# A change to a kernel

A Trainium2 kernel in Tile for eight cores. Each change is traced through the code before it is run; then its result is given, and at the end why.

## The inputs

From the reference program:

~~~python
D_MODEL = 2048
BATCH = 1
SEQ = 512
DEPTH = 1
CHUNK = 64
D_MIX = D_MODEL
SB_HEADS = 8
SB_HEAD_DIM = 128
SB_WIDTH = SB_HEADS * SB_HEAD_DIM
SB_BLOCK = 128
SG_GROUPS = 8
SG_WIDTH = D_MIX - SB_WIDTH
SG_GROUP_DIM = SG_WIDTH // SG_GROUPS
SG_BLOCK = 128
IN_WIDTH = 3 * SB_WIDTH + 2 * SG_WIDTH
PEER_HEADS = 8
PEER_N_KEYS = 128
PEER_N_EXPERTS = PEER_N_KEYS * PEER_N_KEYS
PEER_KEY_DIM = 128
PEER_TOPK = 16
PEER_TOKEN_BLOCK = 128
RMS_EPS = 1e-6
kernel_name = 'hybrid_stickbreak_gmlp_peer'
_drawn_inputs = setup_float32
def setup_float32(seed: int = 0) -> dict:
    key = jax.random.key(0)
    ks = jax.random.split(key, 16)
    f32 = jnp.float32
    nrm = lambda k, shape, scale: jax.random.normal(k, shape, f32) * scale
    gain = lambda k, shape: 1.0 + 0.02 * jax.random.normal(k, shape, f32)
    return {
        'x': jax.random.normal(ks[0], (BATCH, SEQ, D_MODEL), f32),
        'norm_mix': gain(ks[1], (DEPTH, D_MODEL)),
        'w_in': nrm(ks[2], (DEPTH, D_MODEL, IN_WIDTH), D_MODEL ** -0.5),
        'q_norm': gain(ks[3], (DEPTH, SB_HEAD_DIM)),
        'k_norm': gain(ks[4], (DEPTH, SB_HEAD_DIM)),
        'sg_norm': gain(ks[5], (DEPTH, SG_GROUPS, SG_GROUP_DIM)),
        'sg_w': nrm(ks[6], (DEPTH, SG_GROUPS, SG_BLOCK, SG_BLOCK), SG_BLOCK ** -0.5),
        'sg_b': 1.0 + 0.1 * jax.random.normal(ks[7], (DEPTH, SG_GROUPS, SG_BLOCK), f32),
        'out_norm_sb': gain(ks[8], (DEPTH, SB_WIDTH)),
        'out_norm_sg': gain(ks[9], (DEPTH, SG_WIDTH)),
        'w_out': nrm(ks[10], (DEPTH, D_MIX, D_MODEL), D_MIX ** -0.5),
        'norm_ffn': gain(ks[11], (DEPTH, D_MODEL)),
        'peer_w_query': nrm(ks[12], (DEPTH, D_MODEL, PEER_HEADS * 2 * PEER_KEY_DIM), D_MODEL ** -0.5),
        'peer_sub_keys': nrm(ks[13], (DEPTH, 2, PEER_N_KEYS, PEER_KEY_DIM), PEER_KEY_DIM ** -0.5),
        'peer_u': nrm(ks[14], (DEPTH, PEER_N_EXPERTS, D_MODEL), D_MODEL ** -0.5),
        'peer_v': nrm(ks[15], (DEPTH, PEER_N_EXPERTS, D_MODEL), PEER_HEADS ** -0.5),
    }
def setup_float32(seed=0):
    import zlib
    import numpy as np
    out = dict(_drawn_inputs(seed))
    spreads = {}
    factors = {'q_norm': 5.451,
     'k_norm': 5.368,
     'sg_norm': 4.2,
     'out_norm_sb': 3.449,
     'out_norm_sg': 3.451,
     'norm_ffn': 3.034}
    for name, (base, spread) in spreads.items():
        noise = np.random.default_rng([zlib.crc32(name.encode()), seed]).standard_normal(out[name].shape)
        drawn = base * np.exp(spread * noise) if base else spread * noise
        out[name] = __import__('jax').numpy.asarray(drawn.astype(out[name].dtype))
    for name, factor in factors.items():
        out[name] = (out[name] * factor).astype(out[name].dtype)
    return out
def setup_inputs():
    return {k: jnp.asarray(v).astype(jnp.bfloat16) for k, v in setup_float32(0).items()}
~~~

## The kernel

This version passes the check below. Parts that the changes do not touch are left out, as marked.

~~~python
from contextlib import ExitStack
import concourse.bass as bass
from concourse import mybir
from concourse.masks import make_identity
BF = mybir.dt.bfloat16
F32 = mybir.dt.float32
U32 = mybir.dt.uint32
AF = mybir.ActivationFunctionType
ALU = mybir.AluOpType
AX = mybir.AxisListType
GROUPS = [list(range(8))]
EPS = 1e-6
NEG = -3.0e38
KB = 1024
# ... lines 15 to 29 left out
def kernel(tc, ins, outs):
    nc = tc.nc
    out = outs[0]
    with ExitStack() as es:
        const = es.enter_context(tc.sbuf_pool(name="const", bufs=1))
        uvp = es.enter_context(tc.sbuf_pool(name="uvp", bufs=20))
        ph = es.enter_context(tc.sbuf_pool(name="ph", bufs=1))
# ... lines 37 to 45 left out
        def tpf(name):
            return pst.tile([128, 512], F32, name=name, tag="tp")
        def utp(name):
            return psu.tile([128, 1024], BF, name=name, tag="utp")
        def sm(shape, name, dt=F32):
            return small.tile(shape, dt, name=name, tag=name)
# ... lines 52 to 59 left out
        for c in range(4):
            w_c = ph.tile([128, 4, 640], BF, name=f"win{c}", offset=40 * KB + c * 5 * KB)
            win.append(w_c)
# ... lines 63 to 71 left out
        for s_ in (4, 3, 2):
            for c in range(4):
                load_w(c, s_)
# ... lines 75 to 87 left out
        def load_u(g, eng=None):
            us = uvp.tile([128, 2048], BF, name="us", tag="uv")
            (eng or nc.sync).dma_start(out=us[:], in_=ins["peer_u"][0, g * 128:(g + 1) * 128, :])
            return us
# ... lines 92 to 100 left out
        identf = const.tile([128, 128], F32, name="identf")
        make_identity(nc, identf[:])
        ones = const.tile([128, 128], BF, name="ones")
        nc.gpsimd.memset(ones[:], 1.0)
        onesf = const.tile([128, 128], F32, name="onesf")
        nc.gpsimd.memset(onesf[:], 1.0)
        negones = const.tile([128, 128], BF, name="negones")
        nc.gpsimd.memset(negones[:], -1.0)
        negtri = const.tile([128, 128], BF, name="negtri")
        nc.gpsimd.affine_select(out=negtri[:], in_=negones[:], pattern=[[-1, 128]], compare_op=ALU.is_ge,
                                fill=0.0, base=0, channel_multiplier=1)
# ... lines 112 to 114 left out
        nc.gpsimd.affine_select(out=maskneg[:], in_=zeros[:], pattern=[[1, 128]], compare_op=ALU.is_gt,
                                fill=-30000.0, base=0, channel_multiplier=-1)
# ... lines 117 to 119 left out
        nc.gpsimd.iota(iota[:], pattern=[[1, 128], [0, 16]], base=0, channel_multiplier=0,
                       allow_small_or_imprecise_dtypes=True)
        iota16 = const.tile([128, 16, 64], BF, name="iota16")
        nc.gpsimd.iota(iota16[:], pattern=[[1, 16], [0, 64]], base=0, channel_multiplier=0,
                       allow_small_or_imprecise_dtypes=True)
        nc.scalar.preload_act_table_set("natural_log_exp_and_others")
        def rstd_act(dst, src, scale):
            nc.scalar.activation(dst, src, AF.Ln, scale=scale, bias=eps[:, 0:1])
            nc.scalar.activation(dst, dst, AF.Exp, scale=-0.5)
# ... lines 129 to 131 left out
        def sumhilo(dst, allv, o=512, n=4):
            v = allv[:, :, o:o + 2 * n].rearrange("p r (h t) -> p t h r", h=2)
            nc.vector.tensor_reduce(out=dst, in_=v, axis=AX.XY, op=ALU.add)
        wP = tpf("wP")
        for _ in range(7):
# ... lines 137 to 141 left out
        ssx = sm([128, 16], "ssx")
        rsx = sm([128, 4], "rsx")
        junk = ph.tile([128, 512], BF, name="junk", offset=20 * KB)
        junk2 = ph.tile([128, 512], BF, name="junk2", offset=22 * KB)
        hT = ph.tile([128, 16, 512], BF, name="hT", offset=24 * KB)
        qP = big("qP")
        kP = big("kP")
        def xtr(c):
            for t in range(4):
                acc = ssx[:, c * 4 + t:c * 4 + t + 1]
                if t % 2 == 0:
                    nc.vector.scalar_tensor_tensor(out=junk2[:], in0=xt[c][:, t, :], scalar=1.0, in1=xt[c][:, t, :],
                                                   op0=ALU.mult, op1=ALU.mult, accum_out=acc)
                else:
                    nc.scalar.activation(junk[:], xt[c][:, t, :], AF.Square, accum_out=acc)
            for e in range(2):
# ... lines 158 to 162 left out
                for k in range(2):
                    kt = c * 4 + e * 2 + k
                    if e == 0:
                        nc.vector.tensor_scalar(out=hT[:, kt, :], in0=tp[:, k * 512:(k + 1) * 512],
                                                scalar1=gmix[:, kt:kt + 1], scalar2=None, op0=ALU.mult)
                    else:
                        nc.scalar.activation(hT[:, kt, :], tp[:, k * 512:(k + 1) * 512], AF.Copy,
                                             scale=gmix[:, kt:kt + 1])
        def xmm(c, s_, p):
            for k in range(4):
                kt = c * 4 + k
                nc.tensor.matmul(p[:], win[c][:, k, s_ * 128:(s_ + 1) * 128], hT[:, kt, :], start=kt == 0, stop=kt == 15)
# ... lines 175 to 180 left out
        nc.vector.tensor_reduce(out=rsx[:], in_=ssx[:].rearrange("p (c t) -> p t c", c=4), axis=AX.X, op=ALU.add)
        rstd_act(rsx[:], rsx[:], 1.0 / 2048)
        def bcast_rows(dst, col, n, pool, name):
            p = tpf(name + "P")
            for t in range(n):
                dg = pool(f"{name}dg{t}")
                nc.vector.tensor_scalar(out=dg[:], in0=identf[:], scalar1=col[:, t:t + 1], scalar2=None, op0=ALU.mult)
                nc.tensor.matmul(p[:, t * 128:(t + 1) * 128], onesf[:], dg[:], start=True, stop=True)
            nc.vector.tensor_copy(dst, p[:, 0:n * 128])
# ... lines 190 to 192 left out
        ust = [load_u(0), load_u(1)]
        for h in (1, 0):
            w = uvp.tile([128, 8, 256], BF, name="wo", tag="uv")
            nc.sync.dma_start(out=w[:], in_=ins["w_out"][0, h * 1024:(h + 1) * 1024, :].rearrange("(k p) c -> p k c", p=128))
            wo.insert(0, w)
        for h in range(2):
# ... lines 199 to 205 stand in the diff
            for _ in range(n):
                i = fills[0]
                if i >= 32:
                    break
                fills[0] += 1
                g, hf = i // 2, i % 2
                if hf == 0:
                    ut.append(uvp.tile([128, 16, 128], BF, name="ut", tag="uv"))
                if extra and i % 3 == 2:
                    tp = psb.tile([128, 1024], BF, name=f"ut{g}{hf}", tag="big")
                else:
                    tp = utp(f"ut{g}{hf}")
                for k in range(8):
                    kt = hf * 8 + k
                    nc.tensor.transpose(tp[:, k * 128:(k + 1) * 128], ust[g][:, kt * 128:(kt + 1) * 128], ident[:])
                got.append((tp, ut[g][:, hf * 8:(hf + 1) * 8, :].rearrange("p k e -> p (k e)"), hf))
            return got
        def fill_cp(got, engs):
            for (tp, dst, hf), e in zip(got, engs):
                if e == "A":
                    nc.scalar.copy(dst, tp[:])
                else:
                    nc.vector.tensor_copy(dst, tp[:])
        def fill(engs, extra=False):
            for e in engs:
                fill_cp(fill_mm(1, extra), e)
        def wcol(kt, s, n=1):
            return win[kt // 4][:, kt % 4, s * 128:(s + n) * 128]
        with tc.sbuf_pool(name="att", bufs=1) as att:
            def projT(s_, name):
                p = big(name)
                for kt in range(16):
                    nc.tensor.matmul(p[:], wcol(kt, s_), hT[:, kt, :], start=kt == 0, stop=kt == 15)
                return p
            def projt(s_, name, ts=(0, 1, 2, 3), p=None):
                p = p or big(name)
                for t in ts:
                    for kt in range(16):
                        nc.tensor.matmul(p[:, t * 128:(t + 1) * 128], hT[:, kt, t * 128:(t + 1) * 128], wcol(kt, s_),
                                         start=kt == 0, stop=kt == 15)
                return p
            rbx = ph.tile([128, 512], F32, name="rbx", offset=17 * KB)
            bcast_rows(rbx[:], rsx, 4, lambda nm: att.tile([128, 128], F32, name=nm, tag="dgx", bufs=4), "rbx")
            gpq = utp("gpq")
            nc.tensor.transpose(gpq[:, 0:2], prowq[0:2, :], ident[0:2, 0:2])
            gP = projt(4, "gP", (0, 1))
            qx = ph.tile([128, 512], F32, name="qx", offset=12 * KB)
            kx = ph.tile([128, 512], F32, name="kx", offset=14 * KB)
            qsq = att.tile([128, 512], BF, name="qsq")
            ksq = att.tile([128, 512], BF, name="ksq")
            nc.vector.tensor_tensor(out=qx[:], in0=qP[:], in1=rbx[:], op=ALU.mult)
            nc.scalar.activation(qsq[:], qx[:], AF.Square)
            nc.vector.tensor_tensor(out=kx[:], in0=kP[:], in1=rbx[:], op=ALU.mult)
# ... lines 259 to 261 left out
            nc.vector.tensor_scalar(out=gqk[:, 0:1], in0=gqk[:, 0:1], scalar1=128.0 ** -0.5, scalar2=None, op0=ALU.mult)
            qms = tpf("qms")
            nc.tensor.matmul(qms[:], ones[:], qsq[:], start=True, stop=True)
            projt(4, "gP", (2,), gP)
            kms = psu.tile([128, 512], F32, name="kms", tag="utp")
            nc.tensor.matmul(kms[:], ones[:], ksq[:], start=True, stop=True)
            projt(4, "gP", (3,), gP)
            def qk2(qx_, ms, gain, name):
                rs = att.tile([128, 512], F32, name="qkrs", bufs=2)
                rstd_act(rs[:], ms[:], 1.0 / 128)
                dst = att.tile([128, 512], F32, name=name + "n")
                nc.vector.scalar_tensor_tensor(out=dst[:], in0=qx_[:], scalar=gain, in1=rs[:],
                                               op0=ALU.mult, op1=ALU.mult)
# ... lines 275 to 281 stand in the diff
            zv = [z0[:, 0:512], z13[:, 0:384], z2[:, 0:256], z13[:, 384:512]]
            grp = [(z13, 512), (z0, 512), (z2, 256)]
            for j in (3, 1, 0, 2):
# ... lines 285 to 291 stand in the diff
            nc.tensor.transpose(gp2[:, 128:256], sgw[:], ident[:])
            nc.tensor.transpose(gp2[:, 256:384], skey[:, 0, :], ident[:])
            nc.tensor.transpose(gp2[:, 384:512], skey[:, 1, :], ident[:])
# ... lines 295 to 301 stand in the diff
            def nabs(i):
                z_, n = grp[i]
                ab[i] = ph.tile([128, n], F32, name=f"ab{i}", offset=i * 2 * KB)
                nc.scalar.activation(ab[i][:], z_[:, 0:n], AF.Abs)
                nc.scalar.activation(ab[i][:], ab[i][:], AF.Exp, scale=-1.0)
                nc.scalar.activation(ab[i][:], ab[i][:], AF.Ln, bias=1.0)
            def softp(i):
                z_, n = grp[i]
                f = ph.tile([128, n], F32, name=f"sp{i}", offset=6 * KB + i * 2 * KB)
                nc.vector.scalar_tensor_tensor(out=f[:], in0=z_[:, 0:n], scalar=0.0, in1=ab[i][:],
                                               op0=ALU.max, op1=ALU.add)
                sph[i] = att.tile([128, n], BF, name=f"sph{i}")
                spl[i] = att.tile([128, n], BF, name=f"spl{i}")
                nc.vector.tensor_copy(sph[i][:], f[:])
# ... lines 316 to 375 stand in the diff
                                           in1=bB[:, 0:128].unsqueeze(1).to_broadcast([128, 4, 128]),
                                           op0=ALU.mult, op1=ALU.add)
            nc.vector.tensor_tensor(out=ysg[:], in0=ysg[:], in1=uT[:], op=ALU.mult)
            def pay_y(src, gain, name):
                pay = att.tile([128, 520], BF, name=name + "pay")
                sq = att.tile([128, 512], BF, name=name + "ysq")
                if name == "sg":
                    nc.gpsimd.tensor_tensor(out=sq[:], in0=src, in1=src, op=ALU.mult)
                else:
                    nc.scalar.activation(sq[:], src, AF.Square)
                nc.vector.tensor_scalar(out=pay[:, 0:512], in0=src, scalar1=gain, scalar2=None, op0=ALU.mult)
                return pay, sq
            def pay_ss(pay, sq, name):
                sp = tpf(name + "ss")
                for t in range(4):
# ... lines 391 to 401 stand in the diff
            ysg_all = ph.tile([128, 8, 520], BF, name="sgall", offset=60 * KB)
# ... lines 403 to 413 stand in the diff
                rstd_act(rs[:], rs[:], 1.0 / 1024)
                return rs
            rs_sg = ystat(ysg_all, "rssg")
            xP = []
            x1t = ph.tile([128, 4, 256], F32, name="x1t", offset=24 * KB)
            for t in range(4):
                p = big(f"xP{t}")
                xP.append(p)
                for r in range(8):
                    nc.tensor.matmul(p[:, 0:256], ysg_all[:, r, t * 128:(t + 1) * 128], wo[1][:, r, :],
# ... lines 424 to 429 stand in the diff
            xgs = [None] * 4
            def x1_mm(t):
                p = xP[t]
                for r in range(8):
                    nc.tensor.matmul(p[:, 256:512], ysb_all[:, r, t * 128:(t + 1) * 128], wo[0][:, r, :],
                                     start=r == 0, stop=r == 7)
            def x1_el(t):
                x1f = ph.tile([128, 256], F32, name=f"x1f{t}", offset=28 * KB + t * KB)
                nc.vector.scalar_tensor_tensor(out=x1f[:], in0=xP[t][:, 256:512], scalar=rs_sb[:, t:t + 1],
                                               in1=x1t[:, t, :], op0=ALU.mult, op1=ALU.add)
                xg = ph.tile([128, 256], BF, name=f"xg{t}", offset=32 * KB + t * 512)
                nc.vector.tensor_tensor(out=xg[:], in0=x1f[:], in1=bB[:, 128:384], op=ALU.mult)
                xgs[t] = xg
                jk = ph.tile([128, 256], BF, name=f"jk{t}", offset=34 * KB + t * 512)
                nc.scalar.activation(jk[:], x1f[:], AF.Square, accum_out=ss2[:, t:t + 1])
                nc.scalar.copy(x1[:, t, :], x1f[:])
            h2p = [tpb("h2p0"), utp("h2p1")]
            h2pay = []
            def x1_tr(t):
                hf, i = t // 2, t % 2
                for j in range(2):
                    nc.tensor.transpose(h2p[hf][:, j * 256 + i * 128:j * 256 + (i + 1) * 128],
                                        xgs[t][:, j * 128:(j + 1) * 128], ident[:])
            def x1_pay(hf):
                pay = ph.tile([128, 516], BF, name=f"h2pay{hf}", offset=36 * KB + hf * 2 * KB)
                hilo(pay, ss2[:, 2 * hf:2 * hf + 2], 512, 2)
                nc.vector.tensor_copy(pay[:, 0:512], h2p[hf][:, 0:512])
                h2pay.append(pay)
# ... lines 458 to 471 left out
            h2 = [ph.tile([128, 8, 516], BF, name=f"h2{hf}", offset=hf * 8256) for hf in range(2)]
            with tc.collective(replica_groups=GROUPS, shared_outs=[h[:] for h in h2], sems=2) as cc:
                inc = [cc.remote_dma_broadcast_einops(h2[hf][:], h2pay[hf][:], remote_sem=cc.sems[hf],
                                                      repeat="R p f -> S p R f") for hf in range(2)]
                for hf in range(2):
                    cc.wait_inc(cc.sems[hf], inc[hf], acquire=[h2[hf][:]])
            fill("VAVAV", True)
        kts = [(r, j) for r in range(8) for j in range(2)]
        h2s = ph.tile([128, 16, 512], BF, name="h2s", offset=60 * KB)
        with tc.sbuf_pool(name="gb", bufs=1) as gb:
            qa = [big("qa0"), big("qa1")]
            rs2 = sm([128, 4], "rs2")
            def h2stat(hf):
                hs = slice(2 * hf, 2 * hf + 2)
                sumhilo(rs2[:, hs], h2[hf], 512, 2)
                rstd_act(rs2[:, hs], rs2[:, hs], 1.0 / 2048)
                rb = gb.tile([128, 256], BF, name=f"rb{hf}")
                return hs, rb
            def qmm(hf, m):
                for i, (r, j) in enumerate(kts):
                    nc.tensor.matmul(qa[m][:, hf * 256:(hf + 1) * 256], wq[(2 * r + j) // 8][:, (2 * r + j) % 8, m * 128:(m + 1) * 128],
# ... lines 493 to 499 stand in the diff
            qlo = [ph.tile([128, 512], BF, name=f"qlo{m}", offset=58 * KB + m * KB) for m in range(2)]
            qsq = [ph.tile([128, 512], BF, name=f"qsq{m}", offset=21 * KB + m * KB) for m in range(2)]
# ... lines 502 to 535 stand in the diff
            sP = [big("s1P"), big("s2P")]
            def score(m):
                for t in range(4):
# ... lines 539 to 560 stand in the diff
                for t in range(4):
                    s_in = sP[m][:, t * 128:(t + 1) * 128]
                    wk = gb.tile([128, 128], F32, name="wk", bufs=2)
                    nc.vector.max(out=tv[:, m, t, 0:8], in_=s_in)
                    nc.vector.match_replace(out=wk[:], in_to_replace=tv[:, m, t, 0:8], in_values=s_in, imm_value=NEG)
# ... lines 566 to 568 left out
            tib = gb.tile([128, 2, 64], BF, name="tib")
            nc.vector.tensor_copy(tib[:], ti[:].rearrange("p m t k -> p m (t k)"))
            cand = ph.tile([128, 4, 16, 16], F32, name="cand", offset=16896)
            nc.vector.tensor_tensor(out=cand[:], in0=tv[:, 0, :, :].unsqueeze(3).to_broadcast([128, 4, 16, 16]),
                                    in1=tv[:, 1, :, :].unsqueeze(2).to_broadcast([128, 4, 16, 16]), op=ALU.add)
            cv = gb.tile([128, 4, 16], F32, name="cv")
            ci = gb.tile([128, 4, 16], U32, name="ci")
            for t in range(4):
                c_in = cand[:, t, :, :].rearrange("p a b -> p (a b)")
                wk2 = gb.tile([128, 256], F32, name="wk2", bufs=2)
# ... lines 579 to 582 left out
                nc.vector.max_index(out=ci[:, t, 8:16], in_max=cv[:, t, 8:16], in_values=wk2[:])
            trip = gb.tile([128, 3, 64], BF, name="trip")
            gd = gb.tile([128, 4, 16], F32, name="gd")
            nc.vector.tensor_tensor(out=sc[:], in0=sc[:], in1=rs2[:], op=ALU.mult)
            nc.vector.tensor_tensor(out=gd[:], in0=cv[:], in1=cv[:, :, 0:1].to_broadcast([128, 4, 16]), op=ALU.subtract)
# ... lines 588 to 594 stand in the diff
            nc.vector.tensor_tensor(out=trip[:, 2, :].rearrange("p (t k) -> p t k", t=4), in0=gd[:],
                                    in1=gz[:].unsqueeze(2).to_broadcast([128, 4, 16]), op=ALU.mult)
            ab2 = gb.tile([128, 2, 64], U32, name="ab2")
            civ = ci[:].rearrange("p t k -> p (t k)")
            nc.vector.tensor_scalar(out=ab2[:, 0, :], in0=civ, scalar1=4, scalar2=None, op0=ALU.logical_shift_right)
            nc.vector.tensor_scalar(out=ab2[:, 1, :], in0=civ, scalar1=15, scalar2=None, op0=ALU.bitwise_and)
            abb = gb.tile([128, 2, 64], BF, name="abb")
            nc.vector.tensor_copy(abb[:], ab2[:])
            for m in range(2):
                eq = gb.tile([128, 16, 64], BF, name="eq")
                nc.vector.tensor_tensor(out=eq[:], in0=iota16[:],
                                        in1=abb[:, m, :].unsqueeze(1).to_broadcast([128, 16, 64]), op=ALU.is_equal)
                eqv = eq[:].rearrange("p a (t k) -> p t k a", t=4)
                pr_ = ph.tile([128, 4, 16, 16], BF, name=f"pr{m}", offset=56 * KB + m * 2 * KB)
                nc.vector.tensor_tensor(out=pr_[:], in0=eqv,
                                        in1=tib[:, m, :].rearrange("p (t a) -> p t a", t=4).unsqueeze(2).to_broadcast([128, 4, 16, 16]),
                                        op=ALU.mult)
                with nc.allow_low_precision("integers below 128 are exact in bf16"):
                    nc.vector.tensor_reduce(out=trip[:, m, :].rearrange("p (t k) -> p t k", t=4), in_=pr_[:],
                                            axis=AX.X, op=ALU.add)
            src = gb.tile([16, 8, 3, 64], BF, name="src")
            for q0, qn_ in ((0, 2), (2, 1)):
                tr = tpb(f"tr{q0}")
                for q in range(q0, q0 + qn_):
                    for t in range(4):
                        o = (q - q0) * 512 + t * 128
                        nc.tensor.transpose(tr[0:16, o:o + 128], trip[:, q, t * 16:(t + 1) * 16], ident[:])
# ... lines 622 to 628 stand in the diff
                                                     src[:].rearrange("p s q t -> p s (q t)"),
                                                     remote_sem=cc.sems[0], rearrange="R k S t -> S (R k) t")
                cc.wait_inc(cc.sems[0], inc, acquire=[rec[:]])
            gs = ph.tile([128, 128, 64], BF, name="gs", offset=40 * KB)
            for c in range(4):
                oh2 = gb.tile([128, 128, 16], BF, name="oh2", bufs=2)
                oh1 = gb.tile([128, 128, 16], BF, name="oh1", bufs=2)
                tsl = slice(c * 16, (c + 1) * 16)
                nc.vector.tensor_tensor(out=oh2[:], in0=iota[:],
                                        in1=rec[:, 1, tsl].unsqueeze(1).to_broadcast([128, 128, 16]), op=ALU.is_equal)
                nc.vector.tensor_tensor(out=oh1[:], in0=iota[:],
                                        in1=rec[:, 0, tsl].unsqueeze(1).to_broadcast([128, 128, 16]), op=ALU.is_equal)
                nc.vector.tensor_tensor(out=oh1[:], in0=oh1[:],
                                        in1=rec[:, 2, tsl].unsqueeze(1).to_broadcast([128, 128, 16]), op=ALU.mult)
                def gchunk(b, c=c, oh1=oh1, oh2=oh2):
# ... lines 644 to 650 left out
                    nc.scalar.copy(dst, srcv)
                ustage(6 + c, [(4 * b, lambda b=b: gchunk(b)) for b in range(4)])
            grec = ph.tile([128, 8, 16, 64], BF, name="grec", offset=0)
            with tc.collective(replica_groups=GROUPS, shared_outs=[grec[:]], sems=1) as cc:
                inc = cc.remote_dma_broadcast_einops(
                    grec[:].rearrange("p r g t -> p r (g t)"),
                    gs[:].rearrange("p (s g) t -> p s (g t)", s=8),
                    remote_sem=cc.sems[0], rearrange="R p S f -> S p R f")
                cc.wait_inc(cc.sems[0], inc, acquire=[grec[:]])
            for g in range(10, 16):
                ustage(g)
            vt = []
            for g in range(16):
                v_g = uvp.tile([128, 2048], BF, name="vt", tag="uv")
                nc.sync.dma_start(out=v_g[:], in_=ins["peer_v"][0, g * 128:(g + 1) * 128, :])
                vt.append(v_g)
            for g in range(16):
# ... lines 668 to 700 stand in the diff
                subs = []
                a = c0
                while a < c1:
                    n = min(512, c1 - a)
                    o = (a - c0) // 8
                    subs.append((a, n, o))
                    op = big(f"o{t}{a}")
                    for g in range(16):
                        nc.tensor.matmul(op[:, 0:n], act[:, g, t * 128:(t + 1) * 128], vt[g][:, a:a + n],
                                         start=g == 0, stop=g == 15)
                    f = n // 8
                    for i in range(n // 256):
                        b = a // 256 + i
                        ns = 256 // f
                        nc.vector.scalar_tensor_tensor(
                            out=part[:, ns * i:ns * (i + 1), o:o + f],
                            in0=x1[:, t, :].rearrange("p (s f) -> p s f", f=f),
# ... lines 718 to 731 stand in the diff
~~~

## The check

Each version is built for the chip and then run in the instruction-level simulator with its race detector on. The run must end, and the outputs must be finite and agree with the reference within bounds. A version can fail by a data race, a semaphore race, a deadlock, NaN or inf, wrong values, a read of memory that it has not written, or a refusal by the build. The simulator fills memory that was never written with NaN and refuses most reads of bytes that still belong to an earlier tile. Tile gives a tile its slot at its first write; tiles of one tag take their slots in the order in which the code first writes them, while other ready work may be reordered; a deadlock over slots is found when the kernel is built.

## Change 1, to the kernel above

~~~diff
--- before.py
+++ after.py
@@ -199,7 +199,7 @@
             w = uvp.tile([128, 8, 256], BF, name="wq", tag="uv")
             nc.sync.dma_start(out=w[:], in_=ins["peer_w_query"][0, h * 1024:(h + 1) * 1024, :].rearrange("(k p) c -> p k c", p=128))
             wq.append(w)
-        ust += [load_u(g) for g in range(2, 7)]
+        ust += [load_u(g) for g in range(2, 4)]
         fills = [0]
         def fill_mm(n, extra=False):
             got = []
@@ -275,7 +275,20 @@
                 return dst
             qn = qk2(qx, qms, gqk[:, 0:1], "q")
             kn = qk2(kx, kms, gqk[:, 1:2], "k")
-            fl = fill_mm(1)
+            vg = att.tile([128, 512], F32, name="vg")
+            for t in range(4):
+                nc.scalar.activation(vg[:, t * 128:(t + 1) * 128], gP[:, t * 128:(t + 1) * 128], AF.Gelu,
+                                     scale=rsx[:, t:t + 1])
+            nc.scalar.preload_act_table_set("natural_log_exp_and_others")
+            ssv = sm([128, 4], "ssv")
+            vsq = ph.tile([128, 512], F32, name="vsq", offset=22 * KB)
+            nc.vector.tensor_tensor(out=vsq[:], in0=vg[:], in1=vg[:], op=ALU.mult)
+            nc.vector.tensor_reduce(out=ssv[:], in_=vsq[:].rearrange("p (t c) -> p t c", t=4), axis=AX.X, op=ALU.add)
+            rsv = sm([128, 4], "rsv")
+            rstd_act(rsv[:], ssv[:], 1.0 / 128)
+            vb = att.tile([128, 4, 128], BF, name="vb")
+            nc.vector.tensor_tensor(out=vb[:], in0=vg[:].rearrange("p (t c) -> p t c", t=4),
+                                    in1=rsv[:].unsqueeze(2).to_broadcast([128, 4, 128]), op=ALU.mult)
             z0 = big("z0")
             z13 = big("z13")
             z2 = psu.tile([128, 512], F32, name="z2", tag="utp")
@@ -285,7 +298,6 @@
                 nc.tensor.matmul(zv[j], kn[:, j * 128:(j + 1) * 128], qn[:, j * 128:512], start=j != 1, stop=True,
                                  skip_group_check=j == 1)
                 nc.tensor.matmul(zv[j][:, 0:128], ident[:], maskneg[:], start=False, stop=True, skip_group_check=True)
-            fill_cp(fl, "V")
             uP = projT(3, "uP")
             gp2 = tpb("gp2")
             nc.tensor.transpose(gp2[:, 0:3], prows[0:3, :], ident[0:3, 0:3])
@@ -295,7 +307,7 @@
             bBp = psu.tile([128, 512], F32, name="bBp", tag="utp")
             nc.tensor.matmul(bBp[:, 0:128], ones[0:1, :], sgb[0:1, :], start=True, stop=True)
             nc.tensor.matmul(bBp[:, 128:384], ones[0:1, :], nfrow[0:1, :], start=True, stop=True)
-            vP = projt(2, "vP")
+            vP = projt(2, "vP", (0, 1))
             sph = [None] * 3
             spl = [None] * 3
             ab = [None] * 3
@@ -316,60 +328,25 @@
                 nc.vector.tensor_tensor(out=spl[i][:], in0=f[:], in1=sph[i][:], op=ALU.subtract)
             for i in range(3):
                 nabs(i)
-            vg = att.tile([128, 512], F32, name="vg")
-            for t in range(4):
-                nc.scalar.activation(vg[:, t * 128:(t + 1) * 128], gP[:, t * 128:(t + 1) * 128], AF.Gelu,
-                                     scale=rsx[:, t:t + 1])
             softp(0)
-            softp(1)
             us_ = ph.tile([128, 512], F32, name="us_", offset=20 * KB)
             nc.vector.tensor_tensor(out=us_[:], in0=uP[:], in1=rbx[:], op=ALU.mult)
             uT = att.tile([128, 512], BF, name="uT")
             nc.scalar.activation(uT[:], us_[:], AF.Gelu)
             nc.scalar.preload_act_table_set("natural_log_exp_and_others")
-            ssv = sm([128, 4], "ssv")
-            vsq = ph.tile([128, 512], F32, name="vsq", offset=22 * KB)
-            nc.vector.tensor_tensor(out=vsq[:], in0=vg[:], in1=vg[:], op=ALU.mult)
-            nc.vector.tensor_reduce(out=ssv[:], in_=vsq[:].rearrange("p (t c) -> p t c", t=4), axis=AX.X, op=ALU.add)
             gains = const.tile([128, 3], F32, name="gains")
             nc.vector.tensor_copy(gains[:], gp2[:, 0:3])
             sgwT = const.tile([128, 128], BF, name="sgwT")
             nc.vector.tensor_copy(sgwT[:], gp2[:, 128:256])
             nc.vector.memset(sgwT[64:128, 0:64], 0.0)
-            rsv = sm([128, 4], "rsv")
-            rstd_act(rsv[:], ssv[:], 1.0 / 128)
             skT = const.tile([128, 2, 128], BF, name="skT")
             nc.scalar.copy(skT[:].rearrange("p s n -> p (s n)"), gp2[:, 256:512])
             bB = const.tile([128, 384], F32, name="bB")
             nc.scalar.copy(bB[:], bBp[:, 0:384])
-            softp(2)
-            vb = att.tile([128, 4, 128], BF, name="vb")
-            nc.vector.tensor_tensor(out=vb[:], in0=vg[:].rearrange("p (t c) -> p t c", t=4),
-                                    in1=rsv[:].unsqueeze(2).to_broadcast([128, 4, 128]), op=ALU.mult)
-            hv = [[sph[1][:, 0:512], spl[1][:, 0:512]], [sph[0][:, 0:384], spl[0][:, 0:384]],
-                  [sph[2][:, 0:256], spl[2][:, 0:256]], [sph[0][:, 384:512], spl[0][:, 384:512]]]
-            wj = [None] * 4
-            def mass(j):
-                n = 512 - 128 * j
-                z_ = zv[j]
-                for jj in range(3, j, -1):
-                    for p in range(2):
-                        nc.tensor.matmul(z_[:, 128 * (jj - j):n], negones[:], hv[jj][p], start=False, stop=False,
-                                         skip_group_check=True)
-                for p in range(2):
-                    nc.tensor.matmul(z_[:, 0:n], negtri[:], hv[j][p], start=False, stop=p == 1, skip_group_check=True)
-                wj[j] = att.tile([128, n], BF, name=f"w{j}")
-                nc.scalar.activation(wj[j][:], z_[:, 0:n], AF.Exp)
-            vv = att.tile([128, 512], BF, name="vv")
-            for t in range(4):
-                nc.scalar.activation(vv[:, t * 128:(t + 1) * 128], vP[:, t * 128:(t + 1) * 128], AF.Copy,
-                                     scale=rsx[:, t:t + 1])
-            mass(3)
-            mass(2)
             mP = big("mP")
             for t in range(4):
                 nc.tensor.matmul(mP[:, t * 128:(t + 1) * 128], vb[:, t, :], sgwT[:], start=True, stop=True)
-            mass(1)
+            softp(1)
             ysg = att.tile([128, 512], F32, name="ysg")
             nc.vector.scalar_tensor_tensor(out=ysg[:].rearrange("p (t c) -> p t c", t=4),
                                            in0=mP[:].rearrange("p (t c) -> p t c", t=4), scalar=gains[:, 0:1],
@@ -391,11 +368,36 @@
                     nc.tensor.matmul(sp[:, t:t + 1], sq[:, t * 128:(t + 1) * 128], ones[:, 0:1], start=True, stop=True)
                 hilo(pay, sp[:, 0:4])
             pay_sg, sq_sg = pay_y(ysg[:], gains[:, 2:3], "sg")
+            projt(2, "vP", (2, 3), vP)
+            pay_ss(pay_sg, sq_sg, "sg")
+            softp(2)
+            hv = [[sph[1][:, 0:512], spl[1][:, 0:512]], [sph[0][:, 0:384], spl[0][:, 0:384]],
+                  [sph[2][:, 0:256], spl[2][:, 0:256]], [sph[0][:, 384:512], spl[0][:, 384:512]]]
+            wj = [None] * 4
+            def mass(j):
+                n = 512 - 128 * j
+                z_ = zv[j]
+                for jj in range(3, j, -1):
+                    for p in range(2):
+                        nc.tensor.matmul(z_[:, 128 * (jj - j):n], negones[:], hv[jj][p], start=False, stop=False,
+                                         skip_group_check=True)
+                for p in range(2):
+                    nc.tensor.matmul(z_[:, 0:n], negtri[:], hv[j][p], start=False, stop=p == 1, skip_group_check=True)
+                wj[j] = att.tile([128, n], BF, name=f"w{j}")
+                nc.scalar.activation(wj[j][:], z_[:, 0:n], AF.Exp)
+            mass(3)
+            mass(2)
+            vv = att.tile([128, 512], BF, name="vv")
+            for t in range(4):
+                nc.scalar.activation(vv[:, t * 128:(t + 1) * 128], vP[:, t * 128:(t + 1) * 128], AF.Copy,
+                                     scale=rsx[:, t:t + 1])
+            for g in range(4, 7):
+                ust.append(load_u(g, nc.scalar))
+            mass(1)
             mass(0)
             yP = big("yP")
             for j in range(4):
                 nc.tensor.matmul(yP[:, j * 128:512], vv[:, j * 128:(j + 1) * 128], wj[j][:], start=j == 0, stop=j == 3)
-            pay_ss(pay_sg, sq_sg, "sg")
             pay_sb, sq_sb = pay_y(yP[:], gains[:, 1:2], "sb")
             fl = fill_mm(2)
             pay_ss(pay_sb, sq_sb, "sb")
@@ -403,11 +405,9 @@
             ysb_all = ph.tile([128, 8, 520], BF, name="sball", offset=69 * KB)
             with tc.collective(replica_groups=GROUPS, shared_outs=[ysg_all[:], ysb_all[:]], sems=2) as cc:
                 i0 = cc.remote_dma_broadcast_einops(ysg_all[:], pay_sg[:], remote_sem=cc.sems[0], repeat="R p f -> S p R f")
+                cc.wait_inc(cc.sems[0], i0, acquire=[ysg_all[:]])
                 i1 = cc.remote_dma_broadcast_einops(ysb_all[:], pay_sb[:], remote_sem=cc.sems[1], repeat="R p f -> S p R f")
-                cc.wait_inc(cc.sems[0], i0, acquire=[ysg_all[:]])
                 cc.wait_inc(cc.sems[1], i1, acquire=[ysb_all[:]])
-            fill_cp(fl, "VA")
-            fill("VVAVA", True)
             def ystat(allv, name):
                 rs = sm([128, 4], name)
                 sumhilo(rs[:], allv)
@@ -424,6 +424,8 @@
                                      start=r == 0, stop=r == 7)
                 nc.vector.scalar_tensor_tensor(out=x1t[:, t, :], in0=p[:, 0:256], scalar=rs_sg[:, t:t + 1],
                                                in1=x_own[:, t, :], op0=ALU.mult, op1=ALU.add)
+            fill_cp(fl, "VA")
+            fill("VAV", True)
             rs_sb = ystat(ysb_all, "rssb")
             x1 = const.tile([128, 4, 256], BF, name="x1")
             ss2 = sm([128, 4], "ss2")
@@ -493,7 +495,8 @@
                                      h2[hf][:, r, j * 256:(j + 1) * 256], start=i == 0, stop=i == 15)
             def h2scale(hf, rb, r0, r1):
                 for r in range(r0, r1):
-                    nc.vector.tensor_tensor(out=h2s[:, 2 * r:2 * r + 2, hf * 256:(hf + 1) * 256],
+                    eng = nc.gpsimd if r >= 6 else nc.vector
+                    eng.tensor_tensor(out=h2s[:, 2 * r:2 * r + 2, hf * 256:(hf + 1) * 256],
                                             in0=h2[hf][:, r, 0:512].rearrange("p (j t) -> p j t", j=2),
                                             in1=rb[:].unsqueeze(1).to_broadcast([128, 2, 256]), op=ALU.mult)
             qhi = [ph.tile([128, 512], BF, name=f"qhi{m}", offset=56 * KB + m * KB) for m in range(2)]
@@ -502,34 +505,46 @@
             def qsplit(m):
                 nc.scalar.copy(qhi[m][:], qa[m][:])
                 nc.vector.tensor_tensor(out=qlo[m][:], in0=qa[m][:], in1=qhi[m][:], op=ALU.subtract)
-            def rbcast(hf, hs, rb):
-                return bcast_rows(rb[:], rs2[:, hs], 2,
-                                  lambda nm: gb.tile([128, 128], F32, name=nm, tag="dg2", bufs=4), f"rb{hf}")
+            def rb_mm(hf, hs):
+                p = tpf(f"rb{hf}P")
+                for t in range(2):
+                    dg = gb.tile([128, 128], F32, name=f"rb{hf}dg{t}", tag="dg2", bufs=4)
+                    nc.vector.tensor_scalar(out=dg[:], in0=identf[:], scalar1=rs2[:, 2 * hf + t:2 * hf + t + 1], scalar2=None,
+                                            op0=ALU.mult)
+                    nc.tensor.matmul(p[:, t * 128:(t + 1) * 128], onesf[:], dg[:], start=True, stop=True)
+                return p
             qmm(0, 0)
             hs0, rb0 = h2stat(0)
-            rbcast(0, hs0, rb0)
+            p0 = rb_mm(0, hs0)
+            nc.vector.tensor_copy(rb0[:], p0[:, 0:256])
             for g in range(7, 16):
                 ust.append(load_u(g, nc.scalar))
             qmm(0, 1)
-            h2scale(0, rb0, 0, 4)
+            h2scale(0, rb0, 6, 8)
+            h2scale(0, rb0, 0, 1)
             hs1, rb1 = h2stat(1)
-            rbcast(1, hs1, rb1)
-            h2scale(0, rb0, 4, 8)
+            h2scale(0, rb0, 1, 3)
+            p1 = rb_mm(1, hs1)
+            h2scale(0, rb0, 3, 6)
+            nc.vector.tensor_copy(rb1[:], p1[:, 0:256])
             qmm(1, 0)
-            h2scale(1, rb1, 0, 8)
+            h2scale(1, rb1, 6, 8)
+            h2scale(1, rb1, 0, 6)
             qsplit(0)
             qmm(1, 1)
             qsplit(1)
             for m in range(2):
                 nc.scalar.activation(qsq[m][:], qa[m][:], AF.Square)
             act = ph.tile([128, 16, 512], BF, name="act", offset=24 * KB)
-            def ustage(g, hooks=()):
+            def ustage(g, hooks=(), fin=True):
                 ap_ = big(f"a{g}")
                 for i in range(16):
                     for at, fn in hooks:
                         if at == i:
                             fn()
                     nc.tensor.matmul(ap_[:], ut[g][:, i, :], h2s[:, i, :], start=i == 0, stop=i == 15)
+                if not fin:
+                    return ap_
                 nc.scalar.activation(act[:, g, :], ap_[:], AF.Gelu)
             def fa():
                 fill("A")
@@ -539,22 +554,24 @@
                     for i, q_ in enumerate((qhi[m], qlo[m])):
                         nc.tensor.matmul(sP[m][:, t * 128:(t + 1) * 128], q_[:, t * 128:(t + 1) * 128], skT[:, m, :],
                                          start=i == 0, stop=i == 1)
-            score(0)
-            fill("A")
-            score(1)
             ssqP = tpf("ssqP")
-            for t in range(4):
-                for m in range(2):
-                    nc.tensor.matmul(ssqP[:, t:t + 1], qsq[m][:, t * 128:(t + 1) * 128], ones[:, 0:1],
-                                     start=m == 0, stop=m == 1)
             ssq = sm([128, 4], "ssq")
-            nc.scalar.copy(ssq[:], ssqP[:, 0:4])
+            def score1():
+                score(1)
+                for t in range(4):
+                    for m in range(2):
+                        nc.tensor.matmul(ssqP[:, t:t + 1], qsq[m][:, t * 128:(t + 1) * 128], ones[:, 0:1],
+                                         start=m == 0, stop=m == 1)
+                nc.scalar.copy(ssq[:], ssqP[:, 0:4])
+            fa()
+            a0 = ustage(0, ((3, lambda: score(0)), (8, score1)), False)
             sc = sm([128, 4], "sc")
             nc.vector.tensor_tensor(out=sc[:], in0=rs2[:], in1=rs2[:], op=ALU.mult)
             nc.vector.tensor_tensor(out=sc[:], in0=sc[:], in1=ssq[:, 0:4], op=ALU.mult)
             rstd_act(sc[:], sc[:], 1.0 / 256)
-            for g in range(3):
-                ustage(g, ((0, fa), (5, fa), (10, fa)))
+            nc.scalar.activation(act[:, 0, :], a0[:], AF.Gelu)
+            for g in range(1, 3):
+                ustage(g, ((0, fa), (4, fa), (8, fa), (12, fa)))
             tv = gb.tile([128, 2, 4, 16], F32, name="tv")
             ti = gb.tile([128, 2, 4, 16], U32, name="ti")
             for m in range(2):
@@ -588,7 +605,7 @@
             nc.vector.tensor_tensor(out=gd[:], in0=gd[:], in1=sc[:].unsqueeze(2).to_broadcast([128, 4, 16]), op=ALU.mult)
             nc.scalar.activation(gd[:], gd[:], AF.Exp)
             for g in range(3, 5):
-                ustage(g, ((0, fa), (5, fa), (10, fa)))
+                ustage(g, ((0, fa), (4, fa), (8, fa), (12, fa)))
             gz = sm([128, 4], "gz")
             nc.vector.tensor_reduce(out=gz[:], in_=gd[:], axis=AX.X, op=ALU.add)
             nc.vector.reciprocal(gz[:], gz[:])
@@ -622,7 +639,7 @@
                 for q in range(q0, q0 + qn_):
                     nc.vector.tensor_copy(src[:, :, q, :],
                                           tr[0:16, (q - q0) * 512:(q - q0 + 1) * 512].rearrange("p (s t) -> p s t", s=8))
-            ustage(5, ((0, fa), (5, fa), (10, fa)))
+            ustage(5, ((0, fa), (4, fa), (8, fa), (12, fa)))
             rec = gb.tile([128, 3, 64], BF, name="rec")
             with tc.collective(replica_groups=GROUPS, shared_outs=[rec[:]], sems=1) as cc:
                 inc = cc.remote_dma_broadcast_einops(rec[:].rearrange("p q t -> p (q t)"),
@@ -668,33 +685,26 @@
                 nc.vector.tensor_tensor(out=act[:, g, :].rearrange("p (r t) -> p r t", r=8),
                                         in0=act[:, g, :].rearrange("p (r t) -> p r t", r=8),
                                         in1=grec[:, :, g, :], op=ALU.mult)
-            pend = []
-            def finish_piece(n=1):
-                group = [pend.pop(0) for _ in range(n)]
-                rows = []
-                for t, c0, subs, w, base, rcv in group:
-                    oc = ph.tile([128, w], BF, name=f"oc{t}{c0}", offset=56 * KB + t * 512 + c0 // 4)
-                    with nc.allow_low_precision("summed in fp32, rounded once"):
-                        nc.vector.tensor_reduce(out=oc[:], in_=rcv[:].rearrange("p r f -> p f r"), axis=AX.X, op=ALU.add)
-                    rows.append((oc, ph.tile([128, 8, w], BF, name=f"orow{t}{c0}", offset=40 * KB + base)))
-                with tc.collective(replica_groups=GROUPS, shared_outs=[o[:] for _, o in rows], sems=n) as cc:
-                    inc = [cc.remote_dma_broadcast_einops(o[:], oc[:], remote_sem=sem, repeat="R p f -> S p R f")
-                           for (oc, o), sem in zip(rows, cc.sems)]
-                    for (oc, o), sem, i in zip(rows, cc.sems, inc):
-                        cc.wait_inc(sem, i, acquire=[o[:]])
-                for (t, c0, subs, w, base, rcv), (oc, orow) in zip(group, rows):
+            def comm(a2a=(), gather=()):
+                todo = [(rcv, part, dict(rearrange="R p S f -> S p R f")) for part, *_, rcv in a2a]
+                todo = [(o, oc, dict(repeat="R p f -> S p R f")) for _, oc, o in gather] + todo
+                with tc.collective(replica_groups=GROUPS, shared_outs=[d[:] for d, _, _ in todo], sems=len(todo)) as cc:
+                    inc = [cc.remote_dma_broadcast_einops(d[:], s_[:], remote_sem=sem, **kw)
+                           for (d, s_, kw), sem in zip(todo, cc.sems)]
+                    for (d, _, _), sem, i in zip(todo, cc.sems, inc):
+                        cc.wait_inc(sem, i, acquire=[d[:]])
+                for (part, t, c0, subs, w, base, rcv), oc, orow in gather:
                     for a, m, o in subs:
                         nc.sync.dma_start(
                             out=out[0, t * 128:(t + 1) * 128, a:a + m].rearrange("p (s f) -> p s f", s=8),
                             in_=orow[:, :, o:o + m // 8])
-            def send_pieces(ps_):
-                with tc.collective(replica_groups=GROUPS, shared_outs=[p[-1][:] for p in ps_], sems=len(ps_)) as cc:
-                    inc = [cc.remote_dma_broadcast_einops(p[-1][:], p[0][:], remote_sem=sem, rearrange="R p S f -> S p R f")
-                           for p, sem in zip(ps_, cc.sems)]
-                    for p, sem, i in zip(ps_, cc.sems, inc):
-                        cc.wait_inc(sem, i, acquire=[p[-1][:]])
-                pend.extend(p[1:] for p in ps_)
-            def piece(t, c0, c1, after=()):
+            def reduce(pc):
+                part, t, c0, subs, w, base, rcv = pc
+                oc = ph.tile([128, w], BF, name=f"oc{t}{c0}", offset=56 * KB + t * 512 + c0 // 4)
+                with nc.allow_low_precision("summed in fp32, rounded once"):
+                    nc.vector.tensor_reduce(out=oc[:], in_=rcv[:].rearrange("p r f -> p f r"), axis=AX.X, op=ALU.add)
+                return pc, oc, ph.tile([128, 8, w], BF, name=f"orow{t}{c0}", offset=40 * KB + base)
+            def piece(t, c0, c1, hook=None):
                 w = (c1 - c0) // 8
                 base = (t % 2) * 4 * KB + c0 * 2
                 part = ph.tile([128, 8, w], BF, name=f"part{t}{c0}", offset=base)
@@ -718,14 +728,21 @@
                             scalar=omask[:, 7 - b:8 - b],
                             in1=op[:, i * 256:(i + 1) * 256].rearrange("p (s f) -> p s f", f=f),
                             op0=ALU.mult, op1=ALU.add)
-                    if a in after:
-                        finish_piece()
+                    if hook and a == c0:
+                        hook()
                     a += n
                 rcv = ph.tile([128, 8, w], BF, name=f"rcv{t}{c0}", offset=8 * KB + base)
                 return (part, t, c0, subs, w, base, rcv)
-            send_pieces([piece(0, 0, 2048)])
-            send_pieces([piece(1, 0, 2048, (0,))])
-            send_pieces([piece(2, 0, 2048, (0,))])
-            send_pieces([piece(3, 0, 1024, (0,))])
-            send_pieces([piece(3, 1024, 1792, (1024,)), piece(3, 1792, 2048)])
-            finish_piece(2)
+            prev = piece(0, 0, 2048)
+            comm(a2a=[prev])
+            for t in (1, 2):
+                cur = piece(t, 0, 2048, lambda p=prev: comm(gather=[reduce(p)]))
+                comm(a2a=[cur])
+                prev = cur
+            cur = piece(3, 0, 1024, lambda: comm(gather=[reduce(prev)]))
+            comm(a2a=[cur])
+            red = []
+            p1 = piece(3, 1024, 1792, lambda: red.append(reduce(cur)))
+            p2 = piece(3, 1792, 2048)
+            comm(a2a=[p1, p2], gather=red)
+            comm(gather=[reduce(p1), reduce(p2)])
~~~

### Trace

1. The hunks, in the diff's order.
 - Early `ust` loads shrink from 0..6 to 0..3 (tag `uv`, 20 slots).
 - `vg`, `ssv`, `vsq`, `rsv`, `vb` move ahead of `z0`, and `fl = fill_mm(1)` with its `fill_cp` goes.
 - `vP` is split into columns (0, 1) and (2, 3). `softp(1)`, `softp(2)` and `mass` move later, and `us4..us6` load from `nc.scalar`.
 - The wait on `cc.sems[0]` moves before the second broadcast.
 - `fill_cp(fl, "VA")` moves after the `xP` matmuls, and `fill("VVAVA", True)` becomes `fill("VAV", True)`.
 - `h2scale` rows 6 and 7 go to `nc.gpsimd`. `rbcast` becomes `rb_mm` plus a copy.
 - `score`, `ssqP` and `ustage(0)` are interleaved. Hooks become (0, 4, 8, 12).
 - The output pieces go through `comm` and `reduce`.

2. Gate path. `vg` reads `gP` columns 0..3, all written by the three `projt(4, ...)` calls above it, and `rsx`, set by `rstd_act` earlier. `vsq` sits at 22 to 24 KB, over `junk2`, whose last use is in `xtr`. `vb` needs `rsv`, written just above it. `mP` reads `vb` and `sgwT`, both written earlier. This closes.

3. Are all `vP` and `z` bytes in place? `projt(2, "vP", (2, 3), vP)` returns to the same tile, and each column block is its own start-to-stop group that ends before the next begins. `vv` reads all four after that. `mass(3)` reads `hv[3]`, from `sph[0]`. `mass(2)` reads `hv[2]` and `hv[3]`, after `softp(2)`. Each `mass` writes `zv[j]` after the `softp` that reads it. The operands are defined before use.

4. Mixing collective waits: each broadcast has its own semaphore, `cc.sems[0]` and `cc.sems[1]`, with its own increment and `acquire`. The earlier wait concerns only `i0`, so no increment of the second can satisfy it.

5. `rb_mm` indexes `rs2[:, 2 * hf + t]`: columns 0, 1 for hf 0 and 2, 3 for hf 1, as the slices `hs` gave. `rb0` and `rb1` are copied before their `h2scale` calls. Rows for hf 0 are 6..7, 0, 1..2, 3..5; for hf 1, 6..7 and 0..5. All eight are covered. The GpSimd operands `h2s`, `h2` and `rb` are SBUF tiles; the Trainium skill's PSUM page forbids GpSimd only PSUM. Legal.

6. Interleaved scores. `score(0)` fires at i = 3 and `score1` at i = 8 inside the `a0` group. They write `sP` and `ssqP`, tiles other than `ap_`. The skill's PSUM page says a first matmul clears bits only in its own bank, and live tiles do not share a bank, so the `a0` accumulation survives. `ssq` is written in `score1` before `sc` reads it, and `act[:, 0, :]` is written from `a0` afterwards.

7. The transposed expert tiles. `fill_mm` takes `i = fills[0]`, with `g, hf = i // 2, i % 2`; 32 half-fills are needed for g = 0..15. Before the change the printed calls give 1 + 2 + 5 + 5 + 1 + 9 + 6 + 3 = 32, exactly the number needed (9 is `ustage` 0..2, 6 is 3 and 4, 3 is 5).

8. The same count after the change:
 - `fill_mm(2)`: i = 0, 1.
 - `fill("VAV", True)`: i = 2, 3, 4.
 - `fill("VAVAV", True)`: i = 5..9.
 - the bare `fa()`: i = 10.
 - `ustage` 1 and 2, four hooks each: i = 11..18.
 - `ustage` 3 and 4: i = 19..26.
 - `ustage` 5: i = 27..30.

 The sum is 31. `ustage(0)` now carries only score hooks, so it fills nothing.

9. Does anything printed later do i = 31? `ustage(6 + c)` carries `gchunk` hooks only, and `for g in range(10, 16): ustage(g)` has none. The bodies at lines 458 to 471 and 644 to 650 are left out; the passing version's printed calls already reach 32 without them. On the printed lines, `ut[15]` gets its tile at i = 30, where `hf` is 0, and only `[:, 0:8, :]` is written.

10. Who reads the other half? `ustage(15)` runs `nc.tensor.matmul(ap_[:], ut[g][:, i, :], ...)` for i = 0..15, so from i = 8 it reads `ut[15][:, 8:16, :]`. With 20 `uv` slots and at least 6 weight tiles plus 16 `us` tiles before it, that slot held an earlier tile. Those bytes were never written under the name `ut[15]`.

11. `ust` indices: i = 4 needs `ust[2]`, i = 9 needs `ust[4]`, loaded before `mass(1)`; i = 10 needs `ust[5]`; g = 7 and above follow `load_u(7..15)`. `us11..us15` need five slots beyond 20, and `us0..us4` and both `wo` tiles are finished by then. No slot cycle appears there.

12. The moved `fill("VAV", True)` has an extra fill at i = 2, which takes a `big` tile while `xP[0..3]` are still to be read by `x1_el`. With four `big` buffers that would be a cycle at build; with five it fits. The pool sizes are in left-out lines 37 to 45, so this stays undecided.

13. Output tail. The hook for t = 1 binds `p=prev`, piece 0; t = 2 binds piece 1; piece 3 uses `prev`, piece 2; `red` receives the first piece of t = 3. `rcv` of t = 2 reuses the offset of t = 0, reduced during t = 1. All pieces are reduced, gathered and stored, the last two by the final `comm`.

14. Ranking. The missing half-fill follows from the printed counts on every schedule; the `big` question of step 12 depends on an unseen size. The forecast is that the simulator refuses, or finds unwritten, the read of the second half of `ut[15]` in `ustage(15)`. The remaining doubt is a fill in the left-out lines.

Verdict before the run: it reads memory that it has not written, or goes out of bounds (chance of passing: 16 in 100).

### Result

The version read memory that it had not written, or went out of bounds.

~~~text
concourse.bass_interp.WorkerFailure: Worker process crashed during simulation: 1 (exit code 1), 2 (exit code 1), 3 (exit code 1), 4 (exit code 1), 5 (exit code 1), 6 (exit code 1), 7 (exit code 1), 8 (exit code 1)
Worker 1 raised RuntimeError: Attempt to read data for sbuf tensor ut_1590 (id: 192) accessed memory that's potentially conflicting with
- ut_822 (line 213, id: 106)
(The other workers' errors are in this exception's `raised`, and on stderr.)
~~~

## Trying a fix

Steps 8 to 10 found this. `ut_1590` is `ut[15]`, whose second half lacks fill i = 31; `ut_822` is an earlier `ut` tile of the same `uv` slot, still owning those bytes. The fill count must return to 32, so `ustage(5)` takes one more hook.

~~~diff
--- before.py
+++ after.py
@@ -640,5 +640,5 @@
                     nc.vector.tensor_copy(src[:, :, q, :],
                                           tr[0:16, (q - q0) * 512:(q - q0 + 1) * 512].rearrange("p (s t) -> p s t", s=8))
-            ustage(5, ((0, fa), (4, fa), (8, fa), (12, fa)))
+            ustage(5, ((0, fa), (4, fa), (8, fa), (12, fa), (14, fa)))
             rec = gb.tile([128, 3, 64], BF, name="rec")
             with tc.collective(replica_groups=GROUPS, shared_outs=[rec[:]], sems=1) as cc:
~~~

Fill i = 31 now writes `ut[15][:, 8:16, :]` from `ust[15]` well before `ustage(15)` reads it, and the count is 32. It allocates no new `uv` tile, only one more `utp` tile that is copied out at once, so the slot order stays. The remaining risk is a fault in the output tail, through `comm` and `reduce`, which the crash may have hidden; its offsets and order trace clean. Chance of passing: 84 in 100.

The patched version passed the check.

The pass confirms the count: with fill i = 31 made, the read of `ut[15]` closes and no fault follows it, the output tail included; the patched version was not run on a chip. The patch cures the fault. It keeps every part of the change and gives up only the even four hooks in `ustage(5)`. A second bare `fa()` before `ustage(0)` would supply the same fill by the printed code.

## Why change 1 failed

The rule, from the stated check and the message, is that for most reads, this matmul's included, a tile's bytes must be written under its own name before they are read; writes under an earlier tile's name in the same slot do not count. Before the change the printed calls made exactly the 32 fills needed, with none to spare. A chip would be harmed: by the code, `a15` would contract over leftover transposes of another expert group (not run).

The trace in hindsight. Steps 7 to 10 decided it. Step 10 has one count that the printed lines do not support, "at least 6 weight tiles": the printed weight tiles of tag `uv` are two `wo` and two `wq`, so 4, making 4 + 16 + 15 = 35 tiles before `ut[15]`. Slot reuse still follows. Step 9 could not rule out fills in left-out bodies, since calls past 32 do nothing in the passing version; the result fits no fill there. Step 12 left the number of `big` buffers open; the program was built and the patched version keeps `fill("VAV", True)` and passes, so no build cycle exists.

To carry over. When a change redistributes hooks or helper calls that advance a shared counter such as `fills[0]`, recount every call against the number of pieces that the later loop reads.
